# Computing the low halves of the last branch's gate weights with a scaled ScalarE copy and an accumulating GpSimd DMA instead of VectorE

A Trainium2 kernel in raw Bass, reviewed for correctness before it was run.

## The reference

~~~python
import math
import jax, jax.numpy as jnp
from jax import lax
import numpy as np
D_MODEL = 1024
BATCH = 1
SEQ = 512
DEPTH = 1
N_BRANCH = 4
MIX_WIDTH = D_MODEL // N_BRANCH
EPS = 1e-6
Q_BLOCK = 128
A_HEAD_DIM = 64
A_HEADS = MIX_WIDTH // A_HEAD_DIM
IDX_HEADS = 8
IDX_DIM = 32
TOPK_MAX = 256
POOL_WINDOWS = (2, 4, 8, 16)
POOL_GROUPS = len(POOL_WINDOWS)
POOL_GROUP_DIM = MIX_WIDTH // POOL_GROUPS
GMLP_CHUNK = 128
GMLP_GROUPS = 4
GMLP_GROUP_DIM = MIX_WIDTH // GMLP_GROUPS
SB_HEAD_DIM = 64
SB_HEADS = MIX_WIDTH // SB_HEAD_DIM
D_FF = ((8 * D_MODEL + 3 * 256 - 1) // (3 * 256)) * 256
SPLIT_SIZES = (
    MIX_WIDTH, MIX_WIDTH, MIX_WIDTH,
    IDX_HEADS * IDX_DIM,
    IDX_DIM,
    IDX_HEADS,
    MIX_WIDTH,
    MIX_WIDTH, MIX_WIDTH,
    MIX_WIDTH, MIX_WIDTH, MIX_WIDTH,
    N_BRANCH * D_MODEL,
)
D_IN = sum(SPLIT_SIZES)
kernel_name = "hybrid_gated_dsa_pool_gmlp_stickbreak"
def _split_points():
    return [int(c) for c in np.cumsum(np.array(SPLIT_SIZES))[:-1]]
def rms_norm(x, g):
    xf = x.astype(jnp.float32)
    y = xf * lax.rsqrt(jnp.mean(xf * xf, axis=-1, keepdims=True) + EPS)
    return (y * g.astype(jnp.float32)).astype(x.dtype)
def layer_norm(x, g):
    xf = x.astype(jnp.float32)
    mu = jnp.mean(xf, axis=-1, keepdims=True)
    xc = xf - mu
    y = xc * lax.rsqrt(jnp.mean(xc * xc, axis=-1, keepdims=True) + EPS)
    return (y * g.astype(jnp.float32)).astype(x.dtype)
def sparse_indexed_attention(q, k, v, q_idx, k_idx, w_idx, q_norm, k_norm):
    B, S, H, Dh = q.shape
    topk = min(TOPK_MAX, S // 4)
    q = rms_norm(q, q_norm)
    k = rms_norm(k, k_norm)
    scale = Dh ** -0.5
    n_blocks = S // Q_BLOCK
    s_pos = jnp.arange(S)
    k_idx_f = k_idx.astype(jnp.float32)
    def block(i):
        start = i * Q_BLOCK
        qb = lax.dynamic_slice_in_dim(q, start, Q_BLOCK, axis=1)
        qib = lax.dynamic_slice_in_dim(q_idx, start, Q_BLOCK, axis=1).astype(jnp.float32)
        wb = lax.dynamic_slice_in_dim(w_idx, start, Q_BLOCK, axis=1).astype(jnp.float32)
        t_pos = start + jnp.arange(Q_BLOCK)
        head_scores = jax.nn.relu(jnp.einsum('bthd,bsd->bths', qib, k_idx_f))
        idx_score = jnp.einsum('bth,bths->bts', wb, head_scores)
        causal = s_pos[None, :] <= t_pos[:, None]
        idx_score = jnp.where(causal[None], idx_score, -jnp.inf)
        _, sel = lax.top_k(idx_score, topk)
        valid = sel <= t_pos[None, :, None]
        k_sel = jax.vmap(lambda kk, ii: kk[ii])(k, sel)
        v_sel = jax.vmap(lambda vv, ii: vv[ii])(v, sel)
        logits = jnp.einsum('bthd,btkhd->bhtk', qb, k_sel).astype(jnp.float32) * scale
        logits = jnp.where(valid[:, None], logits, -jnp.inf)
        p = jax.nn.softmax(logits, axis=-1).astype(v.dtype)
        return jnp.einsum('bhtk,btkhd->bthd', p, v_sel)
    out = lax.map(block, jnp.arange(n_blocks))
    return out.transpose(1, 0, 2, 3, 4).reshape(B, S, H * Dh)
def multiscale_pool(p, w_grp, scale):
    B, S, _ = p.shape
    pg = p.reshape(B, S, POOL_GROUPS, POOL_GROUP_DIM).astype(jnp.float32)
    csum = jnp.pad(jnp.cumsum(pg, axis=1), ((0, 0), (1, 0), (0, 0), (0, 0)))
    pos = jnp.arange(S)
    means = []
    for g, w in enumerate(POOL_WINDOWS):
        lo_idx = jnp.maximum(pos + 1 - w, 0)
        cnt = jnp.minimum(pos + 1, w).astype(jnp.float32)
        means.append((csum[:, 1:, g] - csum[:, lo_idx, g]) / cnt[None, :, None])
    pooled = jnp.stack(means, axis=2) - pg
    y = jnp.einsum('bsgc,gcd->bsgd', pooled, w_grp.astype(jnp.float32))
    return (y.reshape(B, S, MIX_WIDTH) * scale.astype(jnp.float32)).astype(p.dtype)
def chunked_spatial_gating(u, v, ln_g, w_s, b_s):
    B, S, _ = v.shape
    v = layer_norm(v, ln_g)
    vg = v.reshape(B, S // GMLP_CHUNK, GMLP_CHUNK, GMLP_GROUPS, GMLP_GROUP_DIM)
    mask = jnp.tril(jnp.ones((GMLP_CHUNK, GMLP_CHUNK), dtype=w_s.dtype))
    mixed = jnp.einsum('gts,bnsgd->bntgd', w_s * mask[None], vg)
    mixed = mixed + b_s.T[None, None, :, :, None]
    return u * mixed.reshape(B, S, MIX_WIDTH)
def stick_breaking_attention(q, k, v):
    B, S, H, Dh = q.shape
    scale = Dh ** -0.5
    n_blocks = S // Q_BLOCK
    s_pos = jnp.arange(S)
    def block(i):
        start = i * Q_BLOCK
        qb = lax.dynamic_slice_in_dim(q, start, Q_BLOCK, axis=1)
        t_pos = start + jnp.arange(Q_BLOCK)
        z = jnp.einsum('bthd,bshd->bhts', qb, k).astype(jnp.float32) * scale
        strict = (s_pos[None, :] < t_pos[:, None])[None, None]
        log_1m = jnp.where(strict, jax.nn.log_sigmoid(-z), 0.0)
        tail = lax.cumsum(log_1m, axis=3, reverse=True) - log_1m
        a = jnp.where(strict, jnp.exp(jax.nn.log_sigmoid(z) + tail), 0.0)
        return jnp.einsum('bhts,bshd->bthd', a.astype(v.dtype), v)
    out = lax.map(block, jnp.arange(n_blocks))
    return out.transpose(1, 0, 2, 3, 4).reshape(B, S, H * Dh)
def hybrid_mixer(h, w_in, q_norm, k_norm, pool_w, pool_scale,
                 gm_norm, gm_ws, gm_b, w_branch, w_out):
    B, S, _ = h.shape
    z = h @ w_in
    (aq, ak, av, iq, ik, iw, pin, gu, gv, sq, sk, sv, gl) = jnp.split(z, _split_points(), axis=-1)
    o_a = sparse_indexed_attention(
        aq.reshape(B, S, A_HEADS, A_HEAD_DIM), ak.reshape(B, S, A_HEADS, A_HEAD_DIM),
        av.reshape(B, S, A_HEADS, A_HEAD_DIM), iq.reshape(B, S, IDX_HEADS, IDX_DIM),
        ik, iw, q_norm, k_norm)
    o_b = multiscale_pool(pin, pool_w, pool_scale)
    o_c = chunked_spatial_gating(jax.nn.gelu(gu), jax.nn.gelu(gv), gm_norm, gm_ws, gm_b)
    o_d = stick_breaking_attention(
        sq.reshape(B, S, SB_HEADS, SB_HEAD_DIM), sk.reshape(B, S, SB_HEADS, SB_HEAD_DIM),
        sv.reshape(B, S, SB_HEADS, SB_HEAD_DIM))
    o = jnp.stack([o_a, o_b, o_c, o_d], axis=2)
    proj = jnp.einsum('bsnw,nwd->bsnd', o, w_branch)
    gate = jax.nn.sigmoid(gl.astype(jnp.float32)).reshape(B, S, N_BRANCH, D_MODEL)
    merged = jnp.sum(gate.astype(proj.dtype) * proj, axis=2)
    return merged @ w_out
def swiglu_ffn(h, w_gate, w_up, w_down):
    return (jax.nn.silu(h @ w_gate) * (h @ w_up)) @ w_down
def setup_inputs(seed: int = 0) -> dict:
    key = jax.random.key(seed)
    ks = jax.random.split(key, 17)
    f32 = jnp.float32
    def nrm(k, shape, s):
        return jax.random.normal(k, shape, f32) * s
    return {
        "x": nrm(ks[0], (BATCH, SEQ, D_MODEL), 1.0),
        "mix_norm": 1.0 + nrm(ks[1], (DEPTH, D_MODEL), 0.05),
        "w_in": nrm(ks[2], (DEPTH, D_MODEL, D_IN), D_MODEL ** -0.5),
        "attn_q_norm": 1.0 + nrm(ks[3], (DEPTH, A_HEAD_DIM), 0.05),
        "attn_k_norm": 1.0 + nrm(ks[4], (DEPTH, A_HEAD_DIM), 0.05),
        "pool_w": nrm(ks[5], (DEPTH, POOL_GROUPS, POOL_GROUP_DIM, POOL_GROUP_DIM), POOL_GROUP_DIM ** -0.5),
        "pool_scale": 1.0 + nrm(ks[6], (DEPTH, MIX_WIDTH), 0.05),
        "gmlp_norm": 1.0 + nrm(ks[7], (DEPTH, MIX_WIDTH), 0.05),
        "gmlp_w_s": nrm(ks[8], (DEPTH, GMLP_GROUPS, GMLP_CHUNK, GMLP_CHUNK), GMLP_CHUNK ** -0.5),
        "gmlp_b": 1.0 + nrm(ks[9], (DEPTH, GMLP_GROUPS, GMLP_CHUNK), 0.1),
        "w_branch": nrm(ks[10], (DEPTH, N_BRANCH, MIX_WIDTH, D_MODEL), MIX_WIDTH ** -0.5),
        "w_out": nrm(ks[11], (DEPTH, D_MODEL, D_MODEL), D_MODEL ** -0.5),
        "ffn_norm": 1.0 + nrm(ks[12], (DEPTH, D_MODEL), 0.05),
        "w_ffn_gate": nrm(ks[13], (DEPTH, D_MODEL, D_FF), D_MODEL ** -0.5),
        "w_ffn_up": nrm(ks[14], (DEPTH, D_MODEL, D_FF), D_MODEL ** -0.5),
        "w_ffn_down": nrm(ks[15], (DEPTH, D_FF, D_MODEL), D_FF ** -0.5),
    }
def reference(x, mix_norm, w_in, attn_q_norm, attn_k_norm, pool_w, pool_scale,
              gmlp_norm, gmlp_w_s, gmlp_b, w_branch, w_out, ffn_norm,
              w_ffn_gate, w_ffn_up, w_ffn_down):
    for l in range(DEPTH):
        h = rms_norm(x, mix_norm[l])
        x = x + hybrid_mixer(h, w_in[l], attn_q_norm[l], attn_k_norm[l], pool_w[l],
                             pool_scale[l], gmlp_norm[l], gmlp_w_s[l], gmlp_b[l],
                             w_branch[l], w_out[l])
        h = rms_norm(x, ffn_norm[l])
        x = x + swiglu_ffn(h, w_ffn_gate[l], w_ffn_up[l], w_ffn_down[l])
    return x
_drawn_inputs = setup_inputs
def setup_inputs(seed=0):
    import zlib
    import numpy as np
    out = dict(_drawn_inputs(seed))
    spreads = {}
    factors = {'attn_q_norm': 8.0,
     'attn_k_norm': 8.0,
     'gmlp_norm': 5.109,
     'pool_scale': 3.996,
     'gmlp_b': 2.821,
     'ffn_norm': 3.755}
    for name, (base, spread) in spreads.items():
        noise = np.random.default_rng([zlib.crc32(name.encode()), seed]).standard_normal(out[name].shape)
        drawn = base * np.exp(spread * noise) if base else spread * noise
        out[name] = __import__('jax').numpy.asarray(drawn.astype(out[name].dtype))
    for name, factor in factors.items():
        out[name] = (out[name] * factor).astype(out[name].dtype)
    return out
~~~

## The kernel before

This version passed the check below.

Parts that the change does not touch are left out, as marked.

~~~python
import itertools
from contextlib import ExitStack
import concourse.bass as bass
from concourse import mybir
ALU = mybir.AluOpType
ACT = mybir.ActivationFunctionType
AX = mybir.AxisListType
F32 = mybir.dt.float32
F32R = mybir.dt.float32r
P = 128
EPS = 1e-6
TOPK = 128
POOL_WINDOWS = (2, 4, 8, 16)
PAD = POOL_WINDOWS[-1]
HEADS = 4
HEAD_DIM = 64
IDX_HEADS = 8
IDX_DIM = 32
OUTSIDE = -3.0e38
TAKEN = -3.4e38
BETWEEN = -3.2e38
MASKED = -1.0e30
def hybrid_layer(nc, x, mix_norm, w_in, attn_q_norm, attn_k_norm, pool_w, pool_scale, gmlp_norm,
                 gmlp_w_s, gmlp_b, w_branch, w_out, ffn_norm, w_ffn_gate, w_ffn_up, w_ffn_down, out):
    _, SEQ, D = x.shape
    N_BRANCH, MIX = w_branch.shape[1:3]
    D_FF = w_ffn_gate.shape[2]
    TT = SEQ // P
    KT = D // P
    MT = MIX // P
    CW = 256
    CT = CW // P
    CHUNK = KT * CW
    HALF = D // 2
    KC = CHUNK // HALF
    SCALE = float(HEAD_DIM) ** -0.5
# ... lines 37 to 44 left out
    IK = P // 2
# ... lines 46 to 52 left out
    BRANCHES = (2, 1, 3, 0)
    O_SET = (0, 1, 2, 0)
    for m, n in enumerate(BRANCHES):
        proj = ("proj", w_branch[0, n].rearrange("(k p) d -> p k d", p=P), MT, D, m)
        if m > 0:
            chunks.append(proj)
        for q in range(D // CW):
            chunks.append(("rows", in_cols(w_in, col["gl"] + n * D + q * CW), KT, CW, ("gate", m, q)))
        if m == 0:
            chunks.append(proj)
    def acc_chunks(w, k0, nk, group):
        for half in range(2):
            sizes = [min(KC, nk - k) for k in range(0, nk, KC)]
            if half and nk % KC:
                sizes[-2:] = reversed(sizes[-2:])
            for k, kn in zip(itertools.accumulate(sizes, initial=0), sizes):
                src = w[0, (k0 + k) * P:(k0 + k + kn) * P, half * HALF:(half + 1) * HALF]
                chunks.append(("acc", src.rearrange("(k p) d -> p k d", p=P), kn, HALF,
                               (group + half, k, k == 0, k + kn == nk)))
    acc_chunks(w_out, 0, KT, 0)
    MIXER_CHUNKS = len(chunks)
    PROJ_AT = [c for c in range(MIXER_CHUNKS) if chunks[c][0] == "proj"]
    PAIRS = [D_FF // CW // 2, (D_FF // CW + 1) // 2]
    FF_PART = CT * PAIRS[0]
    HIDDEN = CT * max(PAIRS)
    part_at, down_at = [], []
    for part, pairs in enumerate(PAIRS):
        part_at.append(len(chunks))
        for i in range(pairs):
            for w in (w_ffn_gate, w_ffn_up):
                chunks.append(("ffn", in_cols(w, (part * PAIRS[0] + i) * CW), KT, CW, None))
        down_at.append(len(chunks))
        if part == 0:
            chunks.extend([("down", None, KC, HALF, None)] * 9)
    QT = KC
    assert PAIRS[0] * CT == 2 * QT + CT and PAIRS[1] * CT == 3 * QT and QT * HALF == CHUNK
    DOWN = len(chunks)
    def down_block(stage, k0, half, n=QT):
        r0 = (stage * FF_PART + k0) * P
        return w_ffn_down[0, r0:r0 + n * P, half * HALF:(half + 1) * HALF].rearrange("(k p) d -> p k d", p=P)
    FIRST_DOWN = down_at[0]
    F11, FLEFT, F21, FT2, FT3, FT1, FT4, F22, FRIGHT = range(FIRST_DOWN, FIRST_DOWN + 9)
    chunks[F11] = ("down", down_block(0, 0, 0), QT, HALF, None)
    for c in (FLEFT, FRIGHT):
        chunks[c] = ("down", None, CT, HALF, None)
    DB11, DB21, DPL, DT2, DT3, DT1, DPR, DT4, DB22 = range(DOWN, DOWN + 9)
    DOWN_SRC = {DB11: down_block(1, 0, 0), DB21: down_block(1, QT, 0), DPL: down_block(1, 2 * QT, 0),
# ... lines 100 to 102 left out
    NC = len(chunks)
    DOWN_UNITS = (((F11, "A11", (6, 7), True), (FLEFT, "plain1", (2, 3), False), (F21, "A12", (2, 3), False),
# ... lines 105 to 111 left out
    UNITS = len(DOWN_UNITS[0])
    def unit_tile(stage, n, t):
        return 2 * UNITS * stage + 2 * n + t + 1
    LAST_UNIT = {c: max((stage, n) for stage in range(2) for n, u in enumerate(DOWN_UNITS[stage]) if u[0] == c)
                 for first in (FIRST_DOWN, DOWN) for c in range(first, first + 9)}
    PART_LO = tuple({name: n + 1 for n, name in enumerate(order.split())}
                    for order in ("A12 A11 S2 S3 S1 A22 S4", "A11 A12 S2 S3 S1 A22 S4"))
    X_SUMS = 12
    X_BASE = (2 * TT, 2 * TT + X_SUMS)
    def raw_count(c):
        return c // 2 + 1 - (4 if c > FIRST_DOWN else 0)
    PLAIN = [MIXER_CHUNKS, MIXER_CHUNKS + 1]
    for c in PLAIN:
        chunks[c] = ("plain",) + chunks[c][1:]
    WINO = [c for c in range(NC) if chunks[c][0] == "ffn"]
# ... lines 127 to 132 left out
    QUAD = KT // 2 * P
    W_COLS = 14 * QUAD
    A11, A12, A22, S3, S2, S1, S4 = range(7)
    AQ, AK, AVAL, GVAL = 2, 3, 4, 5
    assert [chunks[c][4] for c in (AQ, AK, AVAL, GVAL)] == ["aq", "ak", "av", "gv"]
    PAIR_AT = {AQ: 2, AK: 0, AVAL: 1, GVAL: 2}
    PAIR_END = {AQ: AK, AVAL: GVAL}
    SUMS_OFF, UP_OFF = 80, 80
    HIGH_OFF = 96
    def hi_pad(c):
        return HIGH_OFF if chunks[c][0] == "ffn" or c == PLAIN[0] else 0
    def w_at(c):
        if c in PAIR_AT:
            return PAIR_AT[c] * CHUNK
# ... lines 147 to 166 left out
    with ExitStack() as ctx:
# ... lines 168 to 176 left out
        def sem(name):
            return ctx.enter_context(nc.semaphore(name))
        KB = 1024
        VECS = KT + 2 * MT + 2
        NORMS = 2 * TT * HEADS + TT
# ... lines 182 to 188 left out
        LINE = 512
        top[0] += LINE // 4
        W_PHASE = top[0] % LINE
        F_PHASE = (W_PHASE + 4 * HIGH_OFF - LINE // 8) % LINE
# ... lines 193 to 218 left out
        PW = PAD + SEQ
# ... lines 220 to 234 left out
        TWO = top[0]
# ... lines 236 to 238 left out
        T_START = in_phase(top[0] + 4 * (W_COLS + HIGH_OFF), F_PHASE)
# ... lines 240 to 242 left out
        AV = top[0]
# ... lines 244 to 262 left out
        KEPT = SEQ * 5 // 2 + 4
        STICK = SEQ * 5 // 2
# ... lines 265 to 309 left out
        MIXN, PSC, GMN, QN, KN = 0, KT, KT + MT, KT + 2 * MT, KT + 2 * MT + 1
        bank = [ctx.enter_context(nc.psum_tensor(f"bank{i}", [P, 512], F32)) for i in range(8)]
# ... lines 312 to 318 left out
        A_BLOCK = {"A11": (slice(0, QT), T1ST), "A21": (slice(0, QT), T2ND), "A12": (slice(QT, 2 * QT), T1ST),
                   "A22": (slice(QT, 2 * QT), T2ND)}
        PLAIN_TILES = (slice(2 * QT, 2 * QT + CT), slice(2 * QT, 3 * QT))
        S_PLACE = {"S1": 2, "S2": 1, "S4": 0, "S3": 3}
# ... lines 323 to 349 left out
            if c in (FLEFT, FRIGHT):
                return w_sum[:, w_at(c):w_at(c) + w_size(c)]
            if c in (FT3, F22, FT1):
                return raw[:, (F11 if c != FT1 else F11 + 1) % 2, :]
            whole = {FT2: f22, FT4: f21, F21: f21, DT3: b12, DT1: b11, DT4: b21, DB22: b22}
            return whole[c][:, :] if c in whole else raw[:, c % 2, :]
        def first_weights(second):
            ks = slice(KT // 2 * second, KT // 2 * (second + 1))
            both = w_hi[:, 0:KT * P].rearrange("p (k c) -> p k c", c=P)[:, ks]
            return both[:, :, 0:IK], both[:, :, IK:P], raw[:, 0, 0:KT * IK].rearrange("p (k c) -> p k c", c=IK)[:, ks]
        def hidden_tile(pair, j):
            return CT * (pair - (PAIRS[0] if pair >= PAIRS[0] else 0)) + j
        def raw_quad(c, j, kk):
            return raw[:, c % 2, :].rearrange("p (kk k j c) -> p kk k j c", kk=2, k=KT // 2, j=CT)[:, kk, :, j, :]
        def quad(w, c, s, n=1):
            at = w_at(c) + s * QUAD + (hi_pad(c) if w is w_hi else 0)
            return w[:, at:at + n * QUAD]
        def pair_of(c):
            part = int(c >= part_at[1])
            i = c - part_at[part]
            return part * PAIRS[0] + i // 2, i % 2
        names = """raw0 raw1 hi_ready lo_ready acc_chunks filled taken0 taken1
            x0 x1s x2 x3 vec_in ws_in gb_in pw_in gain_in x_back const_made corr_made tril_made
            squares_summed var_ready root_ready dve_step pool_step act_step
            rstd_ready h_scaled h_last_scaled h_turned h_hi_ready h_lo_ready vec_turned ws_ready ws_turned
            iw_turned iw_ready mix_in second_hi second_lo ik_moved ik_hi_ready ik_lo_ready first_lo iq_hi_ready iq_stacked iq_lo_stacked idx_filled relu_ready relu_used
            q_hi_ready k_hi_ready stacks_ready rows_zeroed
            qk_scaled qk_turned qk_evac
            v_normed mix_filled mixed_ready windows_summed pooled_ready pool_hi_ready pool_lo_ready pool_filled
            o_hi_ready o_lo_ready sv_hi_ready ones_made sb_filled kept_ready kept_masked beta_ready beta_masked left_ready broken sb_turned
            x1_squared first_hi weight_hi_ready weight_lo_ready sb_out sb_second_ready sb_summed
            bias_ready logits_filled biased_ready prob_summed prob_ready prob_turned
            probT_ready attn_out gated proj_added mg_hi_ready mg_lo_ready
            acc_filled x1_taken h2_scaled h2_turned h2_hi_ready h2_lo_ready h2_copied
            t_made t_hi_ready t_lo_ready sum_made quad_hi_ready quad_lo_ready product_done
            c11_seeded seventh_copied c21_seeded c12_seeded c22_ready gate_taken up_taken
            parked f22_in f21_in f12_in f22_again left_in f_right_in x01_in x23_in
            b11_in b12_in b21_in b22_in right_in s_made s_hi_ready part_lo_ready b_sum_made down_tile down_seeded
            a_hi_ready a_lo_ready stored last_taken last_stored""".split()
        S = {n: sem(n) for n in names}
        taken = [S["taken0"], S["taken1"]]
        raw_ready = [S["raw0"], S["raw1"]]
        x_ready = [S["x0"], S["x1s"], S["x2"], S["x3"]]
        hi_ready, lo_ready, filled = S["hi_ready"], S["lo_ready"], S["filled"]
        block = ctx.enter_context(nc.Block())
        O_DONE = (2, 4, 8, 10)
        SB_QUERIES = {3: (0, 0, 512, 0), 2: (1, 0, 384, 513), 0: (1, 384, 128, 898), 1: (2, 0, 256, 1027)}
        SB_KEYS = ((0, 0), (1, 0), (2, 0), (1, 384))
        SB_COL = (0, 512, 1024, 896)
        SB_AT = {3: 0, 2: 512, 0: 896, 1: 1024}
        SB_PARTS = ((0, 512), (512, 1024), (1024, 1280))
        SB_SUB = ((3,), (2, 0), (1,))
        def head_rows(h):
            return (slice(0, 64), slice(64, 128))[::1 if h % 2 == 0 else -1]
        LAST_TILE = 1
        X_STORED = ((1, 0, 0), (2, 1, 0), (7, 2, 1), (8, 3, 1), (9, 2, 0), (10, 3, 0), (11, 0, 1), (None, 1, 1))
        LAST = (slice(HALF, HALF + HALF // 2), slice(HALF + HALF // 2, D))
        D_SLOT, A_SLOT = 10, 16
        SHARED_PROJ, SHARED_TILES = PROJ_AT[2], 3
        assert (SHARED_PROJ - 1 - A_SLOT) % 2 == 0 and SHARED_PROJ - 1 < A_SLOT + 2 * TT
        IDX_SLOT = 2
        IK_ROWS = IDX_DIM + IDX_HEADS
        def split_early(c):
            return IDX_SLOT <= c - 2 < IDX_SLOT + 4
        def wait_taken(eng, f):
# ... lines 415 to 417 left out
                wait_taken(eng, f)
        def wait_used(eng, c, beside=False):
            kind, _, _, _, what = chunks[c]
            if kind == "ffn":
                eng.wait_ge(S["product_done"], 7 * (wino_index[c] + 1) - (1 if beside else 0))
            elif kind == "down":
                eng.wait_ge(S["down_tile"], unit_tile(*LAST_UNIT[c], 1))
            elif kind != "acc":
                eng.wait_ge(filled, fill_at[c + 1])
            elif what[3]:
                eng.wait_ge(S["acc_filled"], TT * (what[0] + 1))
            else:
                eng.wait_ge(S["acc_chunks"], sum(k[0] == "acc" and not k[4][3] for k in chunks[:c + 1]))
        @block.sync
        def _(sp):
            def load_x(t):
                sp.dma_start(x_sb[:, t, :], x[0, t * P:(t + 1) * P, :]).then_inc(x_ready[t], 16)
            def load(c):
                _, src, nk, cols, _ = chunks[c]
                if c in (part_at[1], part_at[1] + 1):
                    sp.wait_ge(lo_ready, (FT1, F22)[c - part_at[1]] + 1)
                elif c >= 2:
                    sp.wait_ge(lo_ready, c - 1)
                dst = raw[:, c % 2, 0:nk * cols].rearrange("p (k c) -> p k c", c=cols)
                sp.dma_start(dst, src).then_inc(raw_ready[c % 2], 16)
            load_x(0)
            load_x(1)
            sp.wait_ge(x_ready[0], 16)
            load(0)
            load(1)
            load_x(2)
            load_x(3)
            for c in range(2, MIXER_CHUNKS):
                if c == 4:
                    sp.wait_ge(S["iq_hi_ready"], MT)
                    for block_ in (0, 2):
                        for q in range(4):
                            sp.dma_start(iq_stack[32 * block_:32 * block_ + 32, q::4, :].bitcast(F32),
                                         iq_hi[32 * q:32 * q + 32, :, :].bitcast(F32)).then_inc(S["iq_stacked"], 16)
                load(c)
                if c == 26:
                    sp.wait_ge(S["o_lo_ready"], O_DONE[2])
                    sp.wait_ge(S["logits_filled"], HEADS * TT)
# ... lines 461 to 476 left out
            load_block(f21[:, :], 0, QT, 0, "f21_in")
            sp.wait_ge(lo_ready, F11)
            load_block(raw[:, (F11 + 1) % 2, :], 0, 0, 1, "f12_in")
            wait_used(sp, before_at(FLEFT))
            load_block(weights_of(FLEFT), 0, 2 * QT, 0, "left_in", CT)
            sp.wait_ge(lo_ready, FT2 + 1)
            sp.wait_ge(S["b_sum_made"], 4)
            sp.dma_start(x_sb[:, 0:2, :], tokens[:, 0:2, :]).then_inc(S["x01_in"], 16)
            sp.wait_ge(lo_ready, FT3 + 1)
            load_block(raw[:, F11 % 2, :], 0, QT, 1, "f22_again")
            sp.wait_ge(lo_ready, FT4 + 1)
            sp.dma_start(x_sb[:, 2:4, :], tokens[:, 2:4, :]).then_inc(S["x23_in"], 16)
            load(part_at[1])
            wait_used(sp, before_at(FRIGHT))
            load_block(weights_of(FRIGHT), 0, 2 * QT, 1, "f_right_in", CT)
            for c in range(part_at[1] + 1, DPL):
                load(c)
            sp.wait_ge(S["product_done"], 7 * (len(WINO) - 1) + 1)
            load_block(b11[:, :], 1, 0, 0, "b11_in")
            load_block(b12[:, :], 1, 0, 1, "b12_in")
            load(DPL)
            sp.wait_ge(S["product_done"], 7 * len(WINO))
            load_block(b22[:, :], 1, QT, 1, "b22_in")
            load_block(b21[:, :], 1, QT, 0, "b21_in")
            sp.wait_ge(lo_ready, DPL + 1)
            sp.dma_start(raw[:, DPR % 2, :].rearrange("p (k c) -> p k c", c=HALF), DOWN_SRC[DPR])\
                .then_inc(S["right_in"], 16)
# ... lines 504 to 513 left out
        def _(pool):
# ... lines 515 to 576 left out
            def masked(v, value):
                return pool.affine_select(out=v, in_=v, compare_op=ALU.is_gt, fill=value, base=0, pattern=[[-1, P]],
                                          channel_multiplier=1)
            for h in range(HEADS):
                for n, (_, _, w, at) in enumerate(SB_QUERIES.values()):
                    pool.wait_ge(S["kept_ready"], TT * h + n + 1)
                    masked(kept[:, at + w - P:at + w], 1.0).then_inc(S["kept_masked"], 1)
                for n, (i, (_, _, w, _)) in enumerate(SB_QUERIES.items()):
                    pool.wait_ge(S["beta_ready"], 3 * h + (1, 2, 2, 3)[n])
                    masked(beta[:, SB_AT[i] + w - P:SB_AT[i] + w], 0.0).then_inc(S["beta_masked"], 1)
                for n, (i, (_, _, w, at)) in enumerate(SB_QUERIES.items()):
                    pool.wait_ge(S["left_ready"], TT * h + n + 1)
                    pool.wait_ge(S["beta_masked"], TT * h + n + 1)
                    v = beta[:, SB_AT[i]:SB_AT[i] + w]
                    pool.tensor_tensor(v, v, kept[:, at + 1:at + w + 1], ALU.mult).then_inc(S["broken"], 1)
            for m in range(1, N_BRANCH):
                for d in range(KT):
                    y = (m - 1) * KT + d
                    pool.wait_ge(S["gated"], y + 1)
                    if m > 1:
                        pool.wait_ge(S["proj_added"], y + 1 - KT)
                    pool.tensor_tensor(merged[:, d, :], merged[:, d, :], two[:, y % 2, :], ALU.add)\
                        .then_inc(S["proj_added"], 1)
        @block.scalar
        def _(act):
            nact = nc.scalar
            steps = [0]
            def link(ins):
                steps[0] += 1
                ins.then_inc(S["act_step"], 1)
                act.wait_ge(S["act_step"], steps[0])
            def split(c):
                n = chunks[c][2] * chunks[c][3]
                act.wait_ge(raw_ready[c % 2], 16 * raw_count(c))
                if before_at(c) is not None:
                    wait_used(act, before_at(c))
                at = w_at(c) + hi_pad(c)
                nact.activation(w_hi[:, at:at + n], raw[:, c % 2, 0:n], ACT.Copy).then_inc(hi_ready, 1)
            def split_half(c, second):
                n = chunks[c][2] * chunks[c][3] // 2
                part = slice(n * second, n * (second + 1))
                if not second:
                    act.wait_ge(raw_ready[c % 2], 16 * raw_count(c))
                    wait_used(act, before_at(c))
                ins = nact.activation(w_hi[:, w_at(c) + part.start:w_at(c) + part.stop], raw[:, c % 2, part], ACT.Copy)
                if second:
                    ins.then_inc(hi_ready, 1)
            roots = [0]
            def take_root(at):
                roots[0] += 1
                act.wait_ge(S["var_ready"], roots[0])
                nact.activation(root[:, at], stat[:, at], ACT.Sqrt).then_inc(S["root_ready"], 1)
            nact.preload_act_table_set("sqrt_and_others")
            def squares_of(t, cols=slice(0, D)):
                act.wait_ge(x_ready[t], 16)
                nact.activation((act_junk, act_junk2)[t // 2][:, t % 2, cols], x_sb[:, t, cols], ACT.Square,
                                accum_out=stat[:, t:t + 1])\
                    .then_inc(S["squares_summed"], 1)
            def scaled(half):
                t = 2 * half + 1
# ... lines 637 to 644 left out
            def split_first(second):
                high, _, whole = first_weights(second)
                nact.activation(high, whole, ACT.Copy).then_inc(hi_ready if second else S["first_hi"], 1)
            def h_high(half):
                cols = slice(half * SEQ // 2, (half + 1) * SEQ // 2)
                for k in range(KT):
# ... lines 651 to 654 left out
                    nact.activation(h_hi[:, k, cols], bank[3 + n % 5][:, 0:SEQ // 2], ACT.Copy,
                                    scale=vcol[:, MIXN + k:MIXN + k + 1]).then_inc(S["h_hi_ready"], 1)
            squares_of(0)
            squares_of(1, slice(0, HALF))
# ... lines 659 to 664 left out
            for q in range(4):
                at = slice(q * CHUNK // 4, (q + 1) * CHUNK // 4)
                nact.activation(w_hi[:, w_at(1) + at.start:w_at(1) + at.stop], raw[:, 1, at], ACT.Copy)\
                    .then_inc(hi_ready if q == 3 else S["second_hi"], 1)
            squares_of(2)
            squares_of(3)
# ... lines 671 to 674 left out
            split(AK)
            def stack_high(queries, src, heads, scale):
                for x in range(2):
                    own = slice(64 * x, 64 * x + 64)
# ... lines 679 to 682 left out
            def merged_high(d):
                act.wait_ge(S["proj_added"], (N_BRANCH - 2) * KT + d + 1)
                if d == 0:
                    act.wait_ge(S["attn_out"], TT)
                nact.activation(mg_hi[:, d, :], merged[:, d, :], ACT.Copy).then_inc(S["mg_hi_ready"], 1)
            def branch_tiles(c):
                m = chunks[c][4]
                halves_at = (SHARED_TILES + 1, SHARED_TILES + 2) if c == SHARED_PROJ else (1, 4)
                for d in range(SHARED_TILES if c == SHARED_PROJ else 0, KT):
# ... lines 692 to 696 left out
                    else:
                        act.wait_ge(S["gated"], (m - 2) * KT + d + 1)
                    act.wait_ge(filled, f + 1)
                    nact.activation(branch[:, d, :], bank[f % 2][:, :], ACT.Copy).then_inc(taken[f % 2], 1)
            def evac(c):
                kind, _, _, _, what = chunks[c]
                for f in range(fill_at[c], fill_at[c + 1]):
                    j = f - fill_at[c]
                    b = bank[2] if (what, j) == ("iq", 1) else bank[f % 2]
                    if f == fill_at[c + 1] - 1 and D_SLOT + 2 <= c < D_SLOT + HEADS + 2:
                        stick_second(c - D_SLOT - 2)
                    act.wait_ge(filled, f + 1)
                    if what == "ik":
                        nact.activation(relu[0:IK_ROWS, 0, :], b[IK:IK + IK_ROWS, :], ACT.Copy).then_inc(S["ik_moved"], 1)
# ... lines 711 to 772 left out
            def turned_qk(which):
                for pair in range(2):
# ... lines 775 to 777 left out
                    nact.activation((qT, kT)[which][:, pair, :], bank[2 + 2 * which + pair][:, :], ACT.Copy,
                                    scale=vcol[:, v:v + 1]).then_inc(S["qk_evac"], 1)
            def kept_parts(h):
                if h == 0:
# ... lines 782 to 816 left out
            def turned_prob(b):
                w = P * (b + 1)
                for h in range(HEADS):
# ... lines 820 to 822 left out
                    nact.activation(probT[:, h, 0:w], bank[2 + h][:, 0:w], ACT.Copy).then_inc(S["probT_ready"], 1)
            def out_parts(filled_sem, count, branch, b0, scale):
                for i in range(MT):
                    act.wait_ge(filled_sem, count)
# ... lines 827 to 907 left out
            def square(a):
# ... lines 909 to 912 left out
                nact.activation(two[:, a % 2, :], x_sb[:, t, half * HALF:(half + 1) * HALF], ACT.Square,
                                accum_out=sums[:, a:a + 1]).then_inc(S["squares_summed"], 1)
            act.wait_ge(S["proj_added"], (N_BRANCH - 1) * KT)
            split(MIXER_CHUNKS)
            for a in range(TT):
# ... lines 918 to 1082 left out
        def _(dve):
# ... lines 1084 to 1089 left out
            def split(c):
                n = chunks[c][2] * chunks[c][3]
                dve.wait_ge(hi_ready, c + 1)
                at = slice(w_at(c), w_at(c) + n)
                high = slice(at.start + hi_pad(c), at.stop + hi_pad(c))
                vec.tensor_tensor(w_lo[:, at], raw[:, c % 2, 0:n], w_hi[:, high].bitcast(F32), ALU.subtract)\
                    .then_inc(lo_ready, 1)
            def split_half(c, second):
                n = chunks[c][2] * chunks[c][3] // 2
                part = slice(n * second, n * (second + 1))
                at = slice(w_at(c) + part.start, w_at(c) + part.stop)
                dve.wait_ge(hi_ready, c + 1)
                ins = vec.tensor_tensor(w_lo[:, at], raw[:, c % 2, part], w_hi[:, at].bitcast(F32), ALU.subtract)
                ins.then_inc(lo_ready if second else S["dve_step"], 1)
                steps[0] += not second
            roots = [0]
# ... lines 1106 to 1115 left out
            def normed(half):
# ... lines 1117 to 1124 left out
                if half == 0:
                    link(vec.tensor_tensor(stat[:, 1:2], stat[:, 1:2], stat[:, TT:TT + 1], ALU.add))
                vec.tensor_scalar(stat[:, ts], stat[:, ts], 1.0 / D, EPS, ALU.mult, ALU.add).then_inc(S["var_ready"], 1)
                inverse_root(ts)
                for cols in (slice(0, HALF), slice(HALF, D)):
# ... lines 1130 to 1143 left out
            for second in range(2):
                dve.wait_ge(hi_ready if second else S["first_hi"], 1)
                high, low, whole = first_weights(second)
                vec.tensor_tensor(low, whole, high.bitcast(F32), ALU.subtract)\
                    .then_inc(lo_ready if second else S["first_lo"], 1)
                if not second:
                    h_low(0, range(0, 3))
            h_low(0, range(3, KT))
            for q in range(4):
# ... lines 1153 to 1156 left out
                else:
                    dve.wait_ge(hi_ready, 2)
                vec.tensor_tensor(w_lo[:, to], raw[:, 1, at], w_hi[:, to].bitcast(F32), ALU.subtract)\
                    .then_inc(lo_ready if q == 3 else S["second_lo"], 1)
            normed(1)
            h_low(1, range(KT))
            split(AQ)
            split(AK)
            def constants():
                dve.wait_ge(S["corr_made"], 1)
                link(vec.reciprocal(ramp[:, :, :], ramp[:, :, :]))
                for i in range(MT):
                    link(vec.tensor_scalar(ramp[:, i, :], ramp[:, i, :], window[:, i:i + 1], None, ALU.mult))
            def stack_low(queries, src, heads, low, scale):
                for x in range(2):
                    own, other = slice(64 * x, 64 * x + 64), slice(64 - 64 * x, 128 - 64 * x)
# ... lines 1173 to 1180 left out
            def indexer(b):
                w = P * (b + 1)
                acc = score[:, score_at[b]:score_at[b] + w]
                for h in range(IDX_HEADS):
# ... lines 1185 to 1188 left out
                    vec.scalar_tensor_tensor(out=acc, in0=relu[:, n % 4, 0:w], scalar=iw[:, b, h:h + 1],
                                             in1=causal[:, SEQ - w:SEQ] if h == 0 else acc,
                                             op0=ALU.mult, op1=ALU.add).then_inc(S["relu_used"], 1)
                dve.wait_ge(S["relu_used"], IDX_HEADS * b)
            def take_top(b, rounds, last=False):
# ... lines 1194 to 1200 left out
            def norm_sums():
# ... lines 1202 to 1210 left out
                for t in range(TT):
                    link(vec.bn_aggr(mv[:, t, :], bn[:, t, :]))
                vec.tensor_scalar(stat[:, 32:NORMS], mv[:, :, 1], EPS, None, ALU.add).then_inc(S["var_ready"], 1)
            def norm_scale():
                inverse_root(slice(0, NORMS))
# ... lines 1216 to 1250 left out
            def pool_low():
                dve.wait_ge(S["pool_hi_ready"], 1)
                vec.tensor_tensor(pw_lo[:, :, :], pw[:, :, :], pw_hi[:, :, :].bitcast(F32), ALU.subtract)
                vec.tensor_tensor(mean_lo[:, :, PAD:PW], pin[:, :, PAD:PW], mean_hi[:, :, :].bitcast(F32), ALU.subtract)\
                    .then_inc(S["pool_lo_ready"], 1)
            def out_parts(branch, b0, scale):
                for i in range(MT):
                    dve.wait_ge(S["o_hi_ready"], O_DONE[branch] - MT + i + 1)
# ... lines 1259 to 1305 left out
            def shared_tiles(c):
                for d in range(SHARED_TILES):
                    f = fill_at[c] + d
                    dve.wait_ge(S["gated"], (chunks[c][4] - 2) * KT + d + 1)
                    dve.wait_ge(filled, f + 1)
                    vec.tensor_copy(branch[:, d, :], bank[f % 2][:, :]).then_inc(taken[f % 2], 1)
            def normalised(b):
# ... lines 1313 to 1367 left out
                        out_parts(3, 6, None)
            def merged_low(d):
                dve.wait_ge(S["mg_hi_ready"], d + 1)
                vec.tensor_tensor(mg_lo[:, d, :], merged[:, d, :], mg_hi[:, d, :].bitcast(F32), ALU.subtract)\
                    .then_inc(S["mg_lo_ready"], 1)
            def gated(c):
                _, m, q = chunks[c][4]
                for j in range(CT):
                    d = CT * q + j
                    y = (m - 1) * KT + d
                    if q == 0:
                        wait_taken(dve, fill_at[PROJ_AT[m]] + d)
                    wait_taken(dve, fill_at[c] + j)
                    v = two[:, y % 2, :]
                    vec.tensor_tensor(v, v, branch[:, d, :], ALU.mult).then_inc(S["gated"], 1)
                    if m == N_BRANCH - 1 and d > 0:
                        merged_low(d - 1)
                if m == N_BRANCH - 1 and q == D // CW - 1:
                    merged_low(KT - 1)
            for c in range(MIXER_CHUNKS):
                kind, _, _, _, what = chunks[c]
                if AK < c + 1 < MIXER_CHUNKS and (kind, what) != ("proj", 0) and not split_early(c + 1):
                    split(c + 1)
                if what == "ik":
                    dve.wait_ge(S["ik_moved"], 1)
                    vec.tensor_tensor(ikw[0:IK_ROWS, :], bank[0][0:IK_ROWS, :], relu[0:IK_ROWS, 0, :], ALU.add)\
                        .then_inc(taken[0], 1)
                if what == "iq":
                    for j in range(MT):
                        dve.wait_ge(S["iq_hi_ready"], j + 1)
                        b = (fill_at[c] + j) % 2
                        vec.tensor_tensor(iq_lo[:, j, :], bank[2 if j else b][:, :], iq_hi[:, j, :].bitcast(F32),
                                          ALU.subtract).then_inc(taken[b], 1)
                    dve.wait_ge(S["ik_hi_ready"], 1)
                    vec.tensor_tensor(ik_stack[64:96, :], ikw[0:32, :], ik_stack[0:32, :].bitcast(F32),
                                      ALU.subtract).then_inc(S["ik_lo_ready"], 1)
                if what == "sq":
                    dve.wait_ge(S["o_lo_ready"], O_DONE[0])
                if what in ("sq", "sk"):
                    for j in range(MT):
                        if (what, j) == ("sq", 1):
                            pool_means()
                        if (what, j) == ("sk", 0):
# ... lines 1411 to 1429 left out
                if (kind, what) == ("proj", 0):
                    for d in range(KT):
                        if d in (3, 6):
                            split_half(c + 1, d == 6)
                        f = fill_at[c] + d
                        dve.wait_ge(filled, f + 1)
                        if d == 0:
                            wait_chunk_taken(dve, c - 1)
# ... lines 1438 to 1443 left out
                if kind == "acc" and what[0] == 0 and what[3]:
                    for t in range(TT):
# ... lines 1446 to 1449 left out
                        v = x_sb[:, t, (what[0] % 2) * HALF:(what[0] % 2 + 1) * HALF]
                        vec.tensor_tensor(v, v, acc_bank(a)[:, :], ALU.add).then_inc(S["x1_taken"], 1)
                slot(c)
            def h2_low(t):
# ... lines 1454 to 1464 left out
            def add_half(t):
                dve.wait_ge(S["acc_filled"], TT + t + 1)
                v = x_sb[:, t, HALF:D]
                vec.tensor_tensor(v, v, acc_bank(TT + t)[:, :], ALU.add).then_inc(S["x1_taken"], 1)
            def variance(t):
                dve.wait_ge(S["squares_summed"], 4 + TT + t + 1)
                vec.scalar_tensor_tensor(out=stat[:, t:t + 1], in0=sums[:, TT + t:TT + t + 1], scalar=1.0 / D,
                                         in1=stat[:, t:t + 1], op0=ALU.mult, op1=ALU.add).then_inc(S["var_ready"], 1)
            def scaled(t):
                vec.scalar_tensor_tensor(out=h2[:, t, :], in0=x_sb[:, t, :], scalar=rstd[:, t:t + 1],
# ... lines 1475 to 1516 left out
            def weight_sums(c):
# ... lines 1518 to 1521 left out
                wait_used(dve, before_at(c))
                vec.tensor_tensor(s1, raw_quad(c, 1, 0), raw_quad(c, 1, 1), ALU.add).then_inc(S["sum_made"], 1)
                vec.tensor_tensor(s3, raw_quad(c, 0, 0), raw_quad(c, 1, 0), ALU.subtract).then_inc(S["sum_made"], 1)
                dve.wait_ge(S["sum_made"], 4 * m + 1)
# ... lines 1526 to 1528 left out
            def weight_lows(c, step):
# ... lines 1530 to 1535 left out
                elif step == 1:
                    dve.wait_ge(hi_ready, c + 1)
                    vec.tensor_tensor(quad(w_lo, c, A22).rearrange("p (k c) -> p k c", c=P), raw_quad(c, 1, 1),
                                      quad(w_hi, c, A22).bitcast(F32).rearrange("p (k c) -> p k c", c=P), ALU.subtract)                        .then_inc(lo_ready, 1)
                else:
                    s = (S3, S1)[step - 2]
# ... lines 1542 to 1563 left out
            def left_sum(stage, name, a, b, op, made, products=0):
                if products:
                    dve.wait_ge(S["product_done"], 7 * (len(WINO) - 1) + products)
                if made:
                    dve.wait_ge(S["s_made"], 4 * stage + made)
# ... lines 1569 to 1573 left out
            def block_low(c):
                dve.wait_ge(hi_ready, c + 1)
                at = slice(w_at(c), w_at(c) + w_size(c))
                vec.tensor_tensor(w_lo[:, at], weights_of(c), w_hi[:, at].bitcast(F32), ALU.subtract).then_inc(lo_ready, 1)
            def block_sum(dst, a, b):
                vec.tensor_tensor(dst, a, b, ALU.subtract).then_inc(S["b_sum_made"], 1)
            def add_tile(stage, n, t, token_tile, half, since=0):
                dve.wait_ge(S["down_tile"], unit_tile(stage, n, t))
                dve.wait_ge(S["x1_taken"], X_BASE[stage] + since)
                v = x_sb[:, token_tile, half * HALF:(half + 1) * HALF]
                vec.tensor_tensor(v, v, bank[DOWN_UNITS[stage][n][2][t]][:, :], ALU.add).then_inc(S["x1_taken"], 1)
            def first_down():
                dve.wait_ge(S["f12_in"], 16)
                dve.wait_ge(lo_ready, F11 + 1)
                b11_, b12_, b21_, b22_ = raw[:, F11 % 2, :], raw[:, (F11 + 1) % 2, :], f21[:, :], f22[:, :]
                block_sum(b12_, b12_, b11_)
# ... lines 1590 to 1599 left out
                block_sum(b11_, b22_, b11_)
                dve.wait_ge(lo_ready, F21 + 1)
                block_sum(b21_, b21_, b22_)
                block_low(FT3)
# ... lines 1604 to 1640 left out
            for c in WINO:
# ... lines 1642 to 1656 left out
                dve.wait_ge(S["up_taken" if up else "gate_taken"], CT * pair)
                vec.tensor_tensor(f1[:, T1ST], first[:, T1ST], seventh[:, up, :], ALU.add).then_inc(S["c21_seeded"], 1)
                if m == 0:
                    for j in range(CT):
                        dve.wait_ge(filled, fill_at[PLAIN[1]] + j + 1)
                        hidden(0, j, bank[(fill_at[PLAIN[1]] + j) % 2])
                    split_ahead(c + 1, 0, 1)
# ... lines 1664 to 1672 left out
                dve.wait_ge(S["c12_seeded"], m + 1)
                vec.tensor_tensor(f1[:, T2ND], first[:, T1ST], seventh[:, up, :], ALU.add).then_inc(S["c22_ready"], 1)
                if m == 0:
                    split_ahead(c + 1, 2, 3)
# ... lines 1677 to 1746 left out
        def _(pe):
# ... lines 1748 to 2128 left out
            LOWER, UPPER = slice(0, KT // 2), slice(KT // 2, KT)
# ... lines 2130 to 2175 left out
            SEEDED = ({1: 1, 2: 1, 4: 3, 8: 5, 9: 5}, {1: 1, 4: 3, 7: 5, 8: 5})
# ... lines 2177 to 2209 left out
_INS = ["x", "mix_norm", "w_in", "attn_q_norm", "attn_k_norm", "pool_w", "pool_scale", "gmlp_norm", "gmlp_w_s",
        "gmlp_b", "w_branch", "w_out", "ffn_norm", "w_ffn_gate", "w_ffn_up", "w_ffn_down"]
def kernel(**inputs):
# ... lines 2213 to 2218 left out
    for name in _INS:
        a = _np.ascontiguousarray(inputs[name])
        arrays[f"in_{name}_dram"] = a
        args.append(nc.dram_tensor(f"in_{name}_dram", a.shape, _mybir.dt.from_np(a.dtype), kind="ExternalInput").ap())
    shape = inputs["x"].shape
    args.append(nc.dram_tensor("out_0_dram", shape, _mybir.dt.float32, kind="ExternalOutput").ap())
# ... lines 2225 to 2228 left out
~~~

## The change

For three of the last branch's gate weight chunks, the VectorE subtraction that forms the low half is taken off that engine. ScalarE writes the rounded weights to `w_hi` and their negatives to `w_lo`, and a DMA on the GpSimd queue then adds the raw weights onto `w_lo`, leaving raw minus high. The sync engine waits for that DMA, publishes the chunk by raising `lo_ready`, and reuses the raw buffer. VectorE gains time for gating and merging.

~~~diff
--- before.py
+++ after.py
@@ -71,8 +71,9 @@
                                (group + half, k, k == 0, k + kn == nk)))
     acc_chunks(w_out, 0, KT, 0)
     MIXER_CHUNKS = len(chunks)
     PROJ_AT = [c for c in range(MIXER_CHUNKS) if chunks[c][0] == "proj"]
+    ADDED = [c for c in range(MIXER_CHUNKS) if chunks[c][0] == "rows" and chunks[c][4][:2] == ("gate", N_BRANCH - 1)][1:]
     PAIRS = [D_FF // CW // 2, (D_FF // CW + 1) // 2]
     FF_PART = CT * PAIRS[0]
     HIDDEN = CT * max(PAIRS)
     part_at, down_at = [], []
@@ -367,9 +368,9 @@
         def pair_of(c):
             part = int(c >= part_at[1])
             i = c - part_at[part]
             return part * PAIRS[0] + i // 2, i % 2
-        names = """raw0 raw1 hi_ready lo_ready acc_chunks filled taken0 taken1
+        names = """raw0 raw1 hi_ready lo_ready minus_high low_added acc_chunks filled taken0 taken1
             x0 x1s x2 x3 vec_in ws_in gb_in pw_in gain_in x_back const_made corr_made tril_made
             squares_summed var_ready root_ready dve_step pool_step act_step
             rstd_ready h_scaled h_last_scaled h_turned h_hi_ready h_lo_ready vec_turned ws_ready ws_turned
             iw_turned iw_ready mix_in second_hi second_lo ik_moved ik_hi_ready ik_lo_ready first_lo iq_hi_ready iq_stacked iq_lo_stacked idx_filled relu_ready relu_used
@@ -435,8 +436,12 @@
             def load(c):
                 _, src, nk, cols, _ = chunks[c]
                 if c in (part_at[1], part_at[1] + 1):
                     sp.wait_ge(lo_ready, (FT1, F22)[c - part_at[1]] + 1)
+                elif c - 2 in ADDED:
+                    sp.wait_ge(S["low_added"], 16 * (ADDED.index(c - 2) + 1))
+                    sp.wait_ge(lo_ready, c - 2)
+                    sp.sem_inc(lo_ready, 1)
                 elif c >= 2:
                     sp.wait_ge(lo_ready, c - 1)
                 dst = raw[:, c % 2, 0:nk * cols].rearrange("p (k c) -> p k c", c=cols)
                 sp.dma_start(dst, src).then_inc(raw_ready[c % 2], 16)
@@ -594,8 +599,13 @@
                     y = (m - 1) * KT + d
                     pool.wait_ge(S["gated"], y + 1)
                     if m > 1:
                         pool.wait_ge(S["proj_added"], y + 1 - KT)
+                    if m == N_BRANCH - 1 and d % CT == 0 and d // CT < len(ADDED):
+                        c = ADDED[d // CT]
+                        pool.wait_ge(S["minus_high"], d // CT + 1)
+                        pool.dma_start(w_lo[:, w_at(c):w_at(c) + CHUNK], raw[:, c % 2, :], accum_op=ALU.add)\
+                            .then_inc(S["low_added"], 16)
                     pool.tensor_tensor(merged[:, d, :], merged[:, d, :], two[:, y % 2, :], ALU.add)\
                         .then_inc(S["proj_added"], 1)
         @block.scalar
         def _(act):
@@ -611,8 +621,11 @@
                 if before_at(c) is not None:
                     wait_used(act, before_at(c))
                 at = w_at(c) + hi_pad(c)
                 nact.activation(w_hi[:, at:at + n], raw[:, c % 2, 0:n], ACT.Copy).then_inc(hi_ready, 1)
+                if c in ADDED:
+                    nact.activation(w_lo[:, at:at + n], raw[:, c % 2, 0:n], ACT.Copy, scale=-1.0)\
+                        .then_inc(S["minus_high"], 1)
             def split_half(c, second):
                 n = chunks[c][2] * chunks[c][3] // 2
                 part = slice(n * second, n * (second + 1))
                 if not second:
@@ -1385,9 +1398,9 @@
                 if m == N_BRANCH - 1 and q == D // CW - 1:
                     merged_low(KT - 1)
             for c in range(MIXER_CHUNKS):
                 kind, _, _, _, what = chunks[c]
-                if AK < c + 1 < MIXER_CHUNKS and (kind, what) != ("proj", 0) and not split_early(c + 1):
+                if AK < c + 1 < MIXER_CHUNKS and (kind, what) != ("proj", 0) and not split_early(c + 1) and c + 1 not in ADDED:
                     split(c + 1)
                 if what == "ik":
                     dve.wait_ge(S["ik_moved"], 1)
                     vec.tensor_tensor(ikw[0:IK_ROWS, :], bank[0][0:IK_ROWS, :], relu[0:IK_ROWS, 0, :], ALU.add)\
~~~

## The check

The check is the build for the chip, then a run in the instruction-level simulator with its race detector on. The run must end, and the outputs must be finite and agree with the reference within bounds. The ways it can end:

A. it passes
B. a data race: two accesses to the same memory (SBUF, PSUM or DRAM) that nothing orders, a PSUM bank conflict among them
C. a semaphore race: a wait that different increments can meet, or an increment or clear that is not ordered with a wait and can change what the wait sees
D. deadlock or hang: instructions wait on each other for ever, whether the build finds the cycle, the simulator stops, or the run times out
E. NaN or inf turns up in an output or on the way
F. wrong values: finite, but they differ from the reference by more than the check allows
G. a read of memory that was never written or still holds another tile's data, or an access out of bounds
H. the build refuses the kernel: no space, an operand or instruction that the hardware rules do not allow, or a check of the builder such as low-precision accumulation
I. the chip stops the program with an error

## The review, before the run

**Numbering.** There are eleven input chunks (0 to 10). Branch 0 takes 11 to 15, branch 1 takes 16 to 20 and branch 2 takes 21 to 25. Branch 3 has its projection at 26 and gates at 27 to 30; the `w_out` chunks are 31 to 34. So `ADDED` is [28, 29, 30].

**Buffers.**
- `w_lo` slot: ScalarE overwrites it only after `wait_used(act, before_at(c))`, so the old chunk has been consumed. `hi_pad` is 0 for "rows" chunks, so the ScalarE write and the DMA name the same columns. Safe.
- ScalarE write, then DMA: ordered by `pool.wait_ge(S["minus_high"], d // CT + 1)`. Safe.
- `raw` reuse: `load(c)` waits for `low_added`, which follows the DMA's read and both ScalarE reads. Safe.

**`low_added` sharing.** Three DMAs use one semaphore, and partial increments from two in flight would be ambiguous. DMA 29 is issued at d=2 after `gated` ≥ 19, which needs chunk 28 multiplied and therefore DMA 28 landed. DMA 30 at d=4 needs `gated` ≥ 21, hence DMA 29 landed. They never overlap.

**Deadlock.** Chunk 28's DMA waits for chunk 27's first gated tile and for ScalarE's split of 28. Neither needs chunk 28's low half. The same holds one chunk later each time, provided ScalarE splits c+1 before evacuating c, as VectorE's loop does. No cycle found.

**`lo_ready` order.** This semaphore is a running chunk count: PE takes `lo_ready` ≥ c+1 as "chunk c's low half is in place". Until now VectorE raised it in program order. Now two engines raise it.
- 28th increment: VectorE, `split(27)`. The sync engine's `sp.wait_ge(lo_ready, c - 2)` orders its own increments behind it.
- Chunk 28: raised by sync before `load(30)`. Chunk 29: raised by sync before `load(31)`.
- Chunk 30: raised by sync only inside `load(32)`, after `low_added` ≥ 48.
- Chunk 31: raised by VectorE's `split(31)` at the top of its c=30 trip, with only `dve.wait_ge(hi_ready, c + 1)` in front of it.

`hi_ready` ≥ 32 needs `load(31)`, which sync issues before it waits for DMA 30. It also needs the slot's earlier user, chunk 28 if the slots rotate by three. Neither includes DMA 30's completion.

VectorE has passed `merged_low(4)`, which needs `proj_added` ≥ 21. That shows GpSimd issued DMA 30, not that it landed. The DMA moves 1 MiB, several microseconds with its fixed cost; one ScalarE copy and one VectorE subtract of 2048 columns take about 4 µs.

After sync's increment for 29 the count is 30. The 31st increment may come from sync (chunk 30 complete) or from VectorE (chunk 31 complete). A PE wait for 31 is met by either. In the second case PE multiplies by a `w_lo` that still holds the negated high half, or is being changed by the DMA. The new wait guards sync against running ahead of VectorE; nothing guards VectorE against running ahead of sync. This is the place that deserves the least trust.

An ordering would exist if ScalarE split chunk 31 only after evacuating chunk 30. The visible VectorE loop and the `split_early` exception point to splitting one chunk ahead, before evacuation.

**Operands and numerics.** Rounding is symmetric, so the negated copy equals −high. `ACT.Copy` with a scale is already used in `h_high`. The accumulating DMA is on GpSimd, the only queue the Trainium skill's "DMA: Bandwidth & Descriptors" allows for accumulate or cast. `w_lo` is probably float32r and `raw` float32, so this would be accumulate plus cast in one DMA. The builder could refuse that, or round the source before the add and lose the low part. This is the second risk.

**Totals.** Sync's three increments replace VectorE's three, so later `lo_ready` thresholds stay valid.

Chances: A 0.13, B 0.09, C 0.50, D 0.04, E 0.01, F 0.06, G 0.01, H 0.15, I 0.01.

Forecast: C.

## The result

The version failed with a semaphore race.

~~~text
SemaphoreRace: DVE (I-2639) increments semaphore 103:lo_ready from 31 to 32 and is not ordered after PE (I-5742)'s wait for it >= 31, which can be met by SP (I-234) (incremented it to 31) and also by this update: on hardware the wait may pass after either.
~~~

## The repair

A later version passed the same check. Against the failing version:

~~~diff
--- before.py
+++ after.py
@@ -1096,18 +1096,20 @@
         def _(dve):
             vec = nc.vector
             steps = [0]
             def link(ins):
                 steps[0] += 1
                 ins.then_inc(S["dve_step"], 1)
                 dve.wait_ge(S["dve_step"], steps[0])
             def split(c):
                 n = chunks[c][2] * chunks[c][3]
+                if c - 1 in ADDED:
+                    dve.wait_ge(lo_ready, c)
                 dve.wait_ge(hi_ready, c + 1)
                 at = slice(w_at(c), w_at(c) + n)
                 high = slice(at.start + hi_pad(c), at.stop + hi_pad(c))
                 vec.tensor_tensor(w_lo[:, at], raw[:, c % 2, 0:n], w_hi[:, high].bitcast(F32), ALU.subtract)\
                     .then_inc(lo_ready, 1)
             def split_half(c, second):
                 n = chunks[c][2] * chunks[c][3] // 2
                 part = slice(n * second, n * (second + 1))
                 at = slice(w_at(c) + part.start, w_at(c) + part.stop)
~~~

## Why

**The fault.** `lo_ready` is a running count. A waiter for `lo_ready` ≥ n takes it that the low halves of chunks 0 to n − 1 are in place. Before the change the VectorE splits raised it chunk by chunk, in that engine's program order. The change hands three of the increments to the sync engine, in `load`:

`sp.wait_ge(S["low_added"], 16 * (ADDED.index(c - 2) + 1))`
`sp.wait_ge(lo_ready, c - 2)`
`sp.sem_inc(lo_ready, 1)`

**Numbering.** The tool says sync took the count to 31 and VectorE took it from 31 to 32. Sync raises the count to k + 1 for chunk k in `ADDED`, so chunk 30 is in it and chunk 31 is not. With three consecutive gate chunks after the first, `ADDED` is [28, 29, 30].

**Order of events.**
- `split(27)` on VectorE brings the count to 28.
- `load(30)` and `load(31)` on sync bring it to 29 and 30. Both are fixed in order: sync waits for 28 and then 29, and VectorE's next increment needs `hi_ready` ≥ 32. That needs the data of `load(31)`, which sync issues after its second increment.
- Sync's third increment stands in `load(32)`, after `low_added` ≥ 48.
- VectorE skips chunks 28 to 30 through `c + 1 not in ADDED`. At its trip c = 30 it calls `split(31)`, whose only wait is `dve.wait_ge(hi_ready, c + 1)`. Nothing there depends on the DMA for chunk 30 having landed.

From 30, either engine can therefore make the next increment. PE waits for 31. In the simulated run sync came first and VectorE made it 32, but nothing in the code keeps VectorE's increment from being the 31st. That is the message: the wait "can be met by SP (I-234) (incremented it to 31) and also by this update".

The wait `sp.wait_ge(lo_ready, c - 2)` protects one direction only. It stops sync from overtaking VectorE at the first handover, from chunk 27 to 28. The handover back, from 30 to 31, had no such wait.

**The repair.** In VectorE's `split`:

`if c - 1 in ADDED:`
`dve.wait_ge(lo_ready, c)`

In the main loop this holds for c = 31 alone, since 29 and 30 are skipped. VectorE now waits for 31 before its own increment. At that point the only outstanding increment that can bring 31 is sync's, made after `low_added` reached 48. VectorE's increment can then only be 31 to 32, and it is the last crossing between the two engines, because `ADDED` is exhausted.

This is a cure and not a silencing. The new wait enforces the meaning that PE relies on, that a count of 31 includes chunk 30. It adds no cycle that the passing run shows. The DMA for chunk 30 is issued after `gated` ≥ 21, a tile from chunk 29, which comes before VectorE's trip for chunk 30.

Every line of the printed repair belongs to it. The accumulating DMA, the negated copy and the sync increments are unchanged between the failing and the passing version, so none of them had to change for the check to pass.

**Not settled.** How close the race is in time is not shown. The simulated order was the harmless one, and the tool reports the missing order, not a wrong result.

## On a chip

Yes, it could do harm: if VectorE's increment arrives first, PE would pass its wait for 31 and could multiply by a `w_lo` block that still holds −high, or is partly added, giving wrong values without an error. This rests on the code and on the Trainium skill's "DMA: Bandwidth & Descriptors", which says that only the full increment means that all the data has landed; whether chip timing ever produces that order was not run.

## The review in hindsight

The forecast was right in letter and in place. The deciding step was to write down who makes each numbered increment and what precedes it: "The 31st increment may come from sync (chunk 30 complete) or from VectorE (chunk 31 complete)." The tool named the same wait, the same two engines and the same values.

The review also separated "issued" from "landed". It saw that `merged_low(4)` implies GpSimd had issued the DMA for chunk 30 but says nothing of its completion, which closes the most tempting wrong argument for safety.

One point stayed open there: whether ScalarE splits chunk 31 only after evacuating chunk 30. That order would have removed the race, and the tool message shows that no such order existed.

The second risk, accumulate with a possible cast in one DMA, did not materialise. The later version kept that DMA and passed build and values.

## What to carry to other kernels

When increments of a counting semaphore move to a second engine, number every increment near the handover and ask what orders each one after the one before. Here there are two handovers, into the new engine and back out, and each needs something that orders it; a wait at one does not cover the other. A semaphore that a waiter reads, before all its increments are in, as "items 0 to n − 1 are done" needs the increments of those n items to come before any later item's, not just the right total. Evidence that a DMA was issued does not show that its data landed; look for a wait on its full completion count, and check that no DMA in flight that the wait does not count can help to fill that count.
